# A change to a kernel

A Trainium2 kernel in raw Bass. Each change is traced through the code before it is run; then its result is given, and at the end why.

## The inputs

From the reference program:

~~~python
D_MODEL = 1024
BATCH = 1
SEQ = 512
DEPTH = 1
DEC_BATCH = 1
DEC_SEQ = 64
PAST_LEN = 256
CHUNK = 64
GLA_HEADS = 4
GLA_DK = 64
GLA_DV = 128
GLA_LOWRANK = 16
GLA_TAU = 16.0
GLA_BLOCK = 16
ATT_HEADS = 8
ATT_KV_HEADS = 2
ATT_HD = 64
IDX_HEADS = 4
IDX_DIM = 64
TOPK_MAX = 256
D_FF = 2816
EPS = 1e-6
GLA_QK = GLA_HEADS * GLA_DK
GLA_V = GLA_HEADS * GLA_DV
ATT_Q = ATT_HEADS * ATT_HD
ATT_KV = ATT_KV_HEADS * ATT_HD
MIX_WIDTH = GLA_V + ATT_Q
IN_WIDTH = 2 * GLA_QK + GLA_V + GLA_LOWRANK + GLA_V + ATT_Q + 2 * ATT_KV + IDX_HEADS * IDX_DIM + IDX_DIM + IDX_HEADS
kernel_name = 'hybrid_gla_dsa_macaron_stream_step'
_drawn_inputs = setup_inputs
def setup_inputs(seed: int = 0) -> dict:
    key = jax.random.key(seed)
    ks = iter(jax.random.split(key, 40))
    f32 = jnp.float32
    def nrm(shape, scale):
        return jax.random.normal(next(ks), shape, f32) * scale
    def gain(shape):
        return 1.0 + 0.02 * jax.random.normal(next(ks), shape, f32)
    D = D_MODEL
    return {
        'x_prompt': nrm((BATCH, SEQ, D), 1.0),
        'x_sample': nrm((DEC_BATCH, DEC_SEQ, D), 1.0),
        'c_prompt': nrm((BATCH, D), 1.0),
        'c_sample': nrm((DEC_BATCH, D), 1.0),
        'cache_k': nrm((DEPTH, DEC_BATCH, PAST_LEN, ATT_KV_HEADS, ATT_HD), 1.0),
        'cache_v': nrm((DEPTH, DEC_BATCH, PAST_LEN, ATT_KV_HEADS, ATT_HD), 1.0),
        'cache_idx_k': nrm((DEPTH, DEC_BATCH, PAST_LEN, IDX_DIM), 1.0),
        'state_gla': nrm((DEPTH, DEC_BATCH, GLA_HEADS, GLA_DK, GLA_DV), 0.5),
        'w_ada': nrm((DEPTH, D, 9 * D), 0.5 * D ** -0.5),
        'b_ada': nrm((DEPTH, 9 * D), 0.02),
        'g_ffn1': gain((DEPTH, D)),
        'w1_gate': nrm((DEPTH, D, D_FF), D ** -0.5),
        'w1_up': nrm((DEPTH, D, D_FF), D ** -0.5),
        'w1_down': nrm((DEPTH, D_FF, D), D_FF ** -0.5),
        'g_mix': gain((DEPTH, D)),
        'w_in': nrm((DEPTH, D, IN_WIDTH), D ** -0.5),
        'w_a2': nrm((DEPTH, GLA_LOWRANK, GLA_QK), GLA_LOWRANK ** -0.5),
        'b_a': nrm((DEPTH, GLA_QK), 0.1),
        'g_gla': gain((DEPTH, GLA_DV)),
        'g_q': gain((DEPTH, ATT_HD)),
        'g_k': gain((DEPTH, ATT_HD)),
        'w_out': nrm((DEPTH, MIX_WIDTH, D), MIX_WIDTH ** -0.5),
        'g_ffn2': gain((DEPTH, D)),
        'w2_gate': nrm((DEPTH, D, D_FF), D ** -0.5),
        'w2_up': nrm((DEPTH, D, D_FF), D ** -0.5),
        'w2_down': nrm((DEPTH, D_FF, D), D_FF ** -0.5),
        'g_out': gain((DEPTH, D)),
    }
def setup_inputs(seed=0):
    import zlib
    import numpy as np
    out = dict(_drawn_inputs(seed))
    spreads = {}
    factors = {'cache_k': 23.844,
     'state_gla': 3.783,
     'g_ffn1': 8.0,
     'g_gla': 179.603,
     'g_q': 200.0,
     'g_k': 25.048,
     'g_ffn2': 22.531,
     'g_out': 21.742,
     'cache_v': 8.0,
     'cache_idx_k': 6.005}
    for name, (base, spread) in spreads.items():
        noise = np.random.default_rng([zlib.crc32(name.encode()), seed]).standard_normal(out[name].shape)
        drawn = base * np.exp(spread * noise) if base else spread * noise
        out[name] = __import__('jax').numpy.asarray(drawn.astype(out[name].dtype))
    for name, factor in factors.items():
        out[name] = (out[name] * factor).astype(out[name].dtype)
    return out
~~~

## The kernel

This version passes the check below. Parts that the changes do not touch are left out, as marked.

~~~python
from contextlib import ExitStack
import numpy as np
import concourse.bass as bass
from concourse import mybir
ALU = mybir.AluOpType
ACT = mybir.ActivationFunctionType
F32 = mybir.dt.float32
F32R = mybir.dt.float32r
I32 = mybir.dt.int32
P = 128
D = 1024
KD = D // P
DFF = 2816
NF = DFF // P
NPROMPT = 512
NSAMPLE = 64
T = NPROMPT + NSAMPLE
HALF = T // 2
PAST = 256
LSAMPLE = PAST + NSAMPLE
CREDIT = 2
LAG = 4
SPARE = 2
GLA_HEADS, GLA_DK, GLA_DV, LOWRANK = 4, 64, 128, 16
CHUNK, NCHUNK = 64, T // 64
# ... lines 26 to 32 left out
TOPK_PROMPT = min(256, NPROMPT // 4)
# ... lines 34 to 38 left out
NZ = 21
# ... lines 40 to 45 left out
TILES = [(P * i, P, P * (i + 1), TOPK_PROMPT // 8) for i in range(4)] + [(NPROMPT, NSAMPLE, LSAMPLE, TOPK_SAMPLE // 8)]
# ... lines 47 to 56 left out
def program(nc, I, O):
    with ExitStack() as ctx:
        at = [-(-nc.sbuf_base // 64) * 64]
        def place(name, shape, dt=F32, offset=None):
            size = 4 * int(np.prod(shape[1:]))
            if offset is None:
                offset = at[0]
                at[0] += -(-size // 32) * 32
            return nc.alloc_sbuf_tensor_at(name, list(shape), dt, offset=offset)
        x = place("x", [P, KD, T])
# ... lines 67 to 73 stand in the diff
        sumsq = place("sumsq", [P, T])
        rstd = place("rstd", [P, T])
        tmp_a = place("tmp_a", [P, 2, T])
        tmp_b = place("tmp_b", [P, 2, T])
        cond_at = at[0]
        cond_all = place("cond_all", [P, 2, D])
        raw = place("raw", [P, 2, KD, P])
        w_hi = place("w_hi", [P, 2, KD, P], F32R)
        w_lo = place("w_lo", [P, 2, KD, P], F32R)
# ... lines 83 to 85 left out
        h_hi = place("h_hi", [P, KD, T + 2], F32R)
        h_lo = place("h_lo", [P, KD, T + 2], F32R)
        g_at = at[0]
        g_hi = place("g_hi", [P, NF, T], F32R)
        g_lo = place("g_lo", [P, NF, T], F32R)
# ... lines 91 to 138 left out
        mixed_lo = [place(f"mixed_lo{k}", [P, T], F32R, offset=where) for k, where in enumerate(
# ... lines 140 to 151 left out
        acc = ctx.enter_context(nc.psum_tensor("acc", [P, 4, 512], F32))
        aux = ctx.enter_context(nc.psum_tensor("aux", [P, 4, 512], F32))
        def sem(name):
            return ctx.enter_context(nc.semaphore(name))
        def accumulator(b):
            return acc[:, 2 * b:2 * b + 2, 0:HALF]
        def wide(b):
            return aux[:, 2 * b:2 * b + 2, 0:HALF]
        def qk_square(j):
            return (tmp_a[:, 0, :], tmp_a[:, 1, :], tmp_b[:, 0, :], tmp_b[:, 1, :], sumsq[:, :])[j]
# ... lines 162 to 168 stand in the diff
            return mixed_hi[:, k, :]
        def mix_lo(k):
            return mixed_lo[k][:, :]
        def halves(ap):
            return ap.rearrange("p (a n) -> p a n", a=2)
        small_in, x_in, mixer_in = sem("small_in"), sem("x_in"), sem("mixer_in")
        units_in = [sem(f"units_in{n}") for n in range(KD)]
        scond_zero, cond_in, cond_row_in, row_made, row_kept, last_square = (
            sem(n) for n in ("scond_zero", "cond_in", "cond_row_in", "row_made", "row_kept", "last_square"))
        raw_in = [sem(f"raw_in{n}") for n in range(2)]
        ada_in = [sem(f"ada_in{n}") for n in range(2)]
        rounded, split, used = sem("rounded"), sem("split"), sem("used")
# ... lines 181 to 183 left out
        shift_column, xs_rounded, xs_ready, late_used, late_out = (
            sem(n) for n in ("shift_column", "xs_rounded", "xs_ready", "late_used", "late_out"))
        consts_ready, sq_ready, sumsq_ready, ss_ready, rms_ready, rstd_ready, scaled, shifted, h_ready = (
            sem(n) for n in ("consts_ready", "sq_ready", "sumsq_ready", "ss_ready", "rms_ready", "rstd_ready",
                             "scaled", "shifted", "h_ready"))
        silu_ready, g_full, g_rounded, g_ready, x_part, x_added, square_made = (
            sem(n) for n in ("silu_ready", "g_full", "g_rounded", "g_ready", "x_part", "x_added", "square_made"))
# ... lines 191 to 214 left out
        FFN1, DOWN1, Z0, WOUT, FFN2, DOWN2 = np.cumsum([0, 2 * NF, 4 * KD, NZ, KD, 2 * NF]).tolist()
# ... lines 216 to 249 left out
        def _(sp):
# ... lines 251 to 253 left out
            def load_pair(p):
                for j in range(2):
                    sp.wait_ge(ada_step, p * 4 + (2 * j - 2 + SPARE))
# ... lines 257 to 283 left out
            sp.dma_start(gains[:, :, :], I["gains"]).then_inc(small_in, 16)
# ... lines 285 to 295 left out
            sp.wait_ge(used, Z0 + CREDIT)
# ... lines 297 to 328 left out
        def _(pool):
            pool.sem_inc(split, CREDIT)
# ... lines 331 to 350 left out
            def paired(first, count):
                with pool.Fori(0, count // 2) as i:
                    for s in range(2):
                        low_half(i * 2 + (first + s), (first + s) % 2)
# ... lines 355 to 360 left out
            pool.wait_ge(z_ready, NZ + SPARE)
# ... lines 362 to 369 left out
            for i in POOL_SCALED:
# ... lines 371 to 373 left out
                pool.tensor_tensor(o, o, gla_root[:, i, :].rearrange("p (h o) -> p h o", o=1).to_broadcast([P, GLA_HEADS, GLA_DV]),
                                   ALU.mult).then_inc(gla_pool_scaled, 1)
            paired(WOUT + 2, KD)
            ahead(FFN2, DOWN2, 0)
            pool.wait_ge(rstd_ready, 8)
            for n, k in enumerate(Y_POOL):
                pool.wait_ge(y_gained, n + 1)
                pool.tensor_tensor(y[:, k, :], y[:, k, :], rstd[:, :], ALU.mult).then_inc(y_pool_ready, 1)
        @block.scalar
        def _(act):
            steps = [0]
            for s in (z_ready, silu_ready):
                act.sem_inc(s, SPARE)
# ... lines 387 to 390 left out
            def round_unit(n, u, slot, nk=KD):
                act.wait_ge(raw_in[slot], n)
                act.wait_ge(used, u + 1)
                act.activation(w_hi[:, slot, 0:nk, :], raw[:, slot, 0:nk, :], ACT.Copy).then_inc(rounded, 1)
            def round_next(u, nk=KD):
                round_unit(16 * (u // 2 + 1), u, u % 2, nk)
            def rms(n):
                for half in range(2):
                    act.wait_ge(ss_ready, 2 * n + half + 1)
                    act.activation(rstd[:, HALF * half:HALF * (half + 1)], aux[:, half, 0:HALF], ACT.Sqrt, bias=eps,
                                   scale=1.0 / D).then_inc(rms_ready, 1)
            def unnormed(n, d):
                act.wait_ge(mod_ready, n)
                act.wait_ge(x_added, KD * (n - 1) + d + 1 + SPARE)
                for sample, cols in enumerate((slice(0, NPROMPT), slice(NPROMPT, T))):
                    ins = act.activation(h_hi[:, d, cols], x[:, d, cols], ACT.Copy, scale=mod[:, KD * (3 * n + 1) + d, sample:sample + 1])
                ins.then_inc(xs_rounded, 1)
            def last_squares(n):
                act.wait_ge(x_added, KD * n + SPARE)
                act.wait_ge(sumsq_ready, (KD - 1) * (n + 1) - 1 + SPARE)
# ... lines 411 to 416 stand in the diff
                    last_squares(n)
                    unnormed(n, KD - 1)
                rms(n)
# ... lines 420 to 425 stand in the diff
                            act.wait_ge(row_made, row + 1)
                            act.activation(start_row[:, row % 2, :], aux[:, 2 + row % 2, :], ACT.Copy).then_inc(row_kept, 1)
# ... lines 428 to 440 stand in the diff
                    ins.then_inc(shifted, 1)
            def ffn(n, first, down_first, next_size):
                done = NF * (n - 1)
                def silu(f):
# ... lines 445 to 466 stand in the diff
                        if s % 2 == 0:
                            silu(i * 2 + s // 2)
                for s in range(4):
                    round_next(down_first - 2 + s, KD if s < 2 else DOWN_PARTS[s % 2][1])
                    if s % 2 == 0:
                        silu(NF - 2 + s // 2)
                if n == 1:
                    for u in range(4 * KD - 2):
                        round_next(down_first + 2 + u, DOWN_PARTS[u % 2][1])
                        if u % 4 == 3:
                            unnormed(1, u // 4)
                else:
                    with act.Fori(0, KD // 2 - 1) as i:
# ... lines 480 to 482 left out
                    for q in range(6):
                        round_next(down_first + 4 * KD - 6 + q, DOWN_PARTS[q % 2][1])
                for s in range(2 if next_size else 0):
                    round_next(down_first + 4 * KD + s, next_size)
            act.wait_ge(cond_in, 16)
            act.wait_ge(scond_zero, 1)
            act.activation(scond[:, :, 0:2], cond[:, :, :], ACT.Silu).then_inc(cond_ready, 1)
            act.wait_ge(consts_ready, 2)
            for k in range(KD):
                act.wait_ge(x_in, 16)
                if k >= 2:
                    act.wait_ge(sumsq_ready, k - 1 + SPARE)
                if k < KD - 1:
                    act.activation(tmp_b[:, k % 2, :], x[:, k, :], ACT.Square).then_inc(sq_ready, 1)
                else:
                    for half in range(2):
                        cols = slice(HALF * half, HALF * (half + 1))
                        act.activation(tmp_b[:, 1, cols], x[:, k, cols], ACT.Square).then_inc(last_square, 1)
            norm(0, 0)
            act.wait_ge(cond_row_in, 16)
            act.activation(cond_all[:, :, :], cond_all[:, :, :], ACT.Silu).then_inc(cond_all_ready, 1)
            ffn(1, FFN1, DOWN1, KD)
            norm(1, 3 * KD)
            def kept_late(j):
                act.wait_ge(late_out, j + 1)
                for sample, cols in enumerate((slice(0, NPROMPT), slice(NPROMPT, T))):
                    ins = act.activation(z[:, j, cols], z[:, j, cols], ACT.Identity, bias=from_shift[:, j, sample:sample + 1])
                ins.then_inc(z_ready, 1)
            def kept_beside(j):
                act.wait_ge(used, Z0 + 2 + j + 1 + CREDIT)
                if j == 0:
                    act.activation(halves(z[HD:P, TWIN, :]), aux[0:HD, 0:2, 0:HALF], ACT.Copy)
                act.activation(halves(z[:, 2 + j, :]), wide(j), ACT.Copy).then_inc(z_ready, 1)
            def index_weights():
                act.wait_ge(iw_made, 1)
                act.activation(iw[:, 0:3, :], aux[:, 0, 0:96].rearrange("p (i n) -> p i n", i=3), ACT.Copy,
                               scale=(IDX_HEADS * HD) ** -0.5)
                act.activation(iw[0:NSAMPLE, 3, :], aux[0:NSAMPLE, 0, 96:128], ACT.Copy,
                               scale=(IDX_HEADS * HD) ** -0.5).then_inc(iw_ready, 1)
            def positive_logits(m):
# ... lines 523 to 526 left out
                act.activation(tmp_a[0:nq, m % 2, 0:nk], aux[0:nq, 1 + m % 3, 0:nk], ACT.Relu).then_inc(relu_ready, 1)
# ... lines 528 to 550 left out
            def values_by_token():
                act.wait_ge(v_turned, 1)
                act.activation(v_prompt[:, :, :], aux[:, 0, :].rearrange("p (i n) -> p i n", i=4), ACT.Copy).then_inc(v_ready, 1)
                act.activation(v_sample[0:NSAMPLE, 2, :], aux[0:NSAMPLE, 1, 0:P], ACT.Copy).then_inc(v_ready, 1)
# ... lines 555 to 558 left out
            def exponential(m):
# ... lines 560 to 565 left out
                act.activation(prob(m)[0:nq, 0:nk], prob(m)[0:nq, 0:nk], ACT.Exp, scale=-1.0,
                               bias=least[0:nq, m % 4:m % 4 + 1],
# ... lines 568 to 626 left out
            for u in range(4, NZ):
# ... lines 628 to 630 left out
                act.wait_ge(used, Z0 + u + 1 + CREDIT)
                act.activation(halves(z[:, u, :]), accumulator(u % 2),
                               ACT.Silu if GR <= u < GR + 4 else ACT.Copy).then_inc(z_ready, 1)
                between(u, 3)
            def kept_values(i):
                _, nt, _, _ = TILES[i]
                act.wait_ge(v_made, i + 1)
                act.activation(v_tok[0:nt, i, :], acc[0:nt, 0, :], ACT.Copy).then_inc(v_kept, 1)
            def kept_keys(i):
                _, nt, _, _ = TILES[i]
                act.wait_ge(k_made, i + 1)
                act.activation(k_tok[0:nt, i, :], acc[0:nt, 1, 0:2 * P], ACT.Copy).then_inc(k_kept, 1)
            def gla_out(i):
                _, nt, _, _ = TILES[i]
                act.wait_ge(inter_made, i + 1)
                act.activation(o_tok[0:nt, i, :].rearrange("p (b n) -> p b n", b=2), acc[0:nt, 0:2, 0:2 * P], ACT.Copy).then_inc(o_ready, 1)
# ... lines 647 to 659 left out
            for p in range(BESIDE_Z, PAIRS + 2):
                first, second = gla_steps(p)
                pair_begun(p)
                for s in first:
                    gla_step(s)
                pair_ended(p)
                if p == PAIRS - 1:
                    act.preload_act_table(ACT.Sqrt)
# ... lines 668 to 678 left out
            for d in range(KD):
                round_next(WOUT + 2 + d)
                if d < KD - 1:
                    unnormed(2, d)
            norm(2, 6 * KD)
            ffn(2, FFN2, DOWN2, 0)
            act.preload_act_table(ACT.Sqrt)
            rms(3)
            for k in Y_POOL:
                act.activation(y[:, k, :], x[:, k, :], ACT.Copy, scale=gains[:, 3, k:k + 1]).then_inc(y_gained, 1)
            for half in range(2):
                act.wait_ge(rstd_ready, 6 + half + 1)
                act.activation(aux[:, 2 + half, 0:HALF], rstd[:, HALF * half:HALF * (half + 1)], ACT.Copy).then_inc(rstd_kept, 1)
        @block.tensor
        def _(pe):
            pe.sem_inc(used, CREDIT)
            def product(u, slot, b, operand_hi, operand_lo, ks, first=True, last=True):
                pe.wait_ge(split, u + (1 + CREDIT))
                for n, k in enumerate(ks):
                    for m, (w, a) in enumerate(((w_hi, operand_hi), (w_hi, operand_lo), (w_lo, operand_hi))):
                        for half in range(2):
                            ins = pe.matmul(acc[:, 2 * b + half, 0:HALF], w[:, slot, n, :],
                                            a(k)[:, HALF * half:HALF * (half + 1)],
                                            start=first and n == 0 and m == 0, stop=last and n == len(ks) - 1 and m == 2)
                ins.then_inc(used, 1)
            def product_pair(u, arrived, before, hi, lo, place=acc, order=tuple(range(KD)), beside=None):
                for step in range(KD + LAG):
                    if beside and step == 3:
                        beside()
                    for b, at_k in ((0, step), (1, step - LAG)):
                        if not 0 <= at_k < KD:
                            continue
                        if at_k == 0:
                            pe.wait_ge(split, u + b + 1 + CREDIT)
                        if b == 0:
                            pe.wait_ge(arrived, before + at_k + 1)
                        k = order[at_k]
                        for m, (w, a) in enumerate(((w_hi, hi), (w_hi, lo), (w_lo, hi))):
                            for half in range(2):
                                ins = pe.matmul(place[:, 2 * b + half, 0:HALF], w[:, (u + b) % 2, k, :], a(k)[:, HALF * half:HALF * (half + 1)],
# ... lines 719 to 725 stand in the diff
                            continue
                        if k == 0:
# ... lines 728 to 744 stand in the diff
                for half in range(2):
                    pe.matmul(aux[:, half, 0:HALF], ones[:, :], sumsq[:, HALF * half:HALF * (half + 1)],
                              start=True, stop=False)
                for half in range(2):
                    pe.wait_ge(last_square, 2 * n + 1 + half)
                    pe.matmul(aux[:, half, 0:HALF], ones[:, :], tmp_b[:, 1, HALF * half:HALF * (half + 1)],
                              start=False, stop=True).then_inc(ss_ready, 1)
            def ffn(n, first, down_first):
                done = NF * (n - 1)
                def hidden(f):
                    pe.wait_ge(silu_ready, f + (done + SPARE))
                    product(f * 2 + first, first % 2, 0, tokens(h_hi), tokens(h_lo), range(KD))
                    pe.wait_ge(g_full, f + (done + SPARE))
                    product(f * 2 + (first + 1), (first + 1) % 2, 1, tokens(h_hi), tokens(h_lo), range(KD))
                pe.wait_ge(silu_ready, done + SPARE)
                pe.wait_ge(g_full, done + SPARE)
                if n == 1:
# ... lines 762 to 770 stand in the diff
                    pe.wait_ge(g_full if j else silu_ready, NF * n + SPARE)
                    for q, (k0, nk) in enumerate(DOWN_PARTS):
                        if j == 0:
                            pe.wait_ge(g_ready, NF * (n - 1) + k0 + nk + SPARE)
                        product(down_first + 4 * j + q, (down_first + q) % 2, j, tokens(g_hi), tokens(g_lo), range(k0, k0 + nk), q == 0, q == 3)
                with pe.Fori(1, KD // 2) as i:
                    for j in range(2):
                        pe.wait_ge(x_added, i * 2 + (2 * KD * (n - 1) + j - 1 + SPARE))
                        for q, (k0, nk) in enumerate(DOWN_PARTS):
                            product(i * 8 + (down_first + 4 * j + q), (down_first + q) % 2, j, tokens(g_hi), tokens(g_lo), range(k0, k0 + nk),
# ... lines 781 to 784 left out
            def start_columns(n):
                pe.wait_ge(row_kept, n + 1)
                pe.wait_ge(small_in, 48)
                pe.wait_ge(rms_ready, 2)
                if n >= 2:
                    pe.wait_ge(shift_ready, n - 1)
                for u in range(4):
                    ins = pe.matmul(aux[:, n % 2, 2 * u:2 * u + 2], start_row[:, n % 2, P * u:P * u + P], start_sum_of[:, :],
                                    start=True, stop=True)
                ins.then_inc(start_sum, 1)
            def start_rows(n):
                if n >= 2:
                    pe.wait_ge(row_kept, n - 1)
                for k in range(KD):
                    if k % (KD // 2) == 0:
                        pe.wait_ge(units_in[2 * n + k // (KD // 2)], 16)
                    group = slice(GROUP * (k % 4), GROUP * (k % 4) + GROUP)
                    ins = pe.matmul(aux[group, 2 + n % 2, :], scond[:, k, :], ada_units[:, n, k, :],
# ... lines 803 to 816 left out
            unnormed_pair(1, Z0)
            product_pair(Z0 + 2, h_ready, KD, tokens(h_hi), tokens(h_lo), aux)
            def index_weights():
                pe.wait_ge(z_ready, 4 + SPARE)
                pe.wait_ge(mixer_in, MIXER_LOADS)
                for n, (t0, nq, _, _) in enumerate(TILES[1:]):
                    ins = pe.transpose(aux[0:nq, 0, 32 * n:32 * n + 32], z[GA_ROW:GA_ROW + 32, GA, t0:t0 + nq],
# ... lines 824 to 842 left out
            def values_by_token():
                pe.wait_ge(z_ready, AV + 1 + SPARE)
# ... lines 845 to 847 left out
                pe.transpose(aux[0:NSAMPLE, 1, 0:P], z[:, AV, NPROMPT:T], ident).then_inc(v_turned, 1)
# ... lines 849 to 864 left out
            def pair_scores(p):
# ... lines 866 to 873 left out
                for kv in range(KV_HEADS):
                    rows = slice(HD * kv, HD * kv + HD)
                    keys = kT_sample[rows, :] if ti == SAMPLE else z[rows, AK, 0:nk]
                    pe.matmul(aux[0:nq, kv, 0:nk], z[rows, AQ + r, t0:t0 + nq], keys, start=True, stop=True).then_inc(s_made, 1)
# ... lines 878 to 891 left out
            def weigh(p):
# ... lines 893 to 898 left out
                last = -(-nk // P) - 1
# ... lines 900 to 950 left out
            for u in range(4, NZ):
                if u < 6:
                    pe.wait_ge(late_out, u - 3)
                else:
                    pe.wait_ge(z_ready, u - 1 + SPARE)
                pe.wait_ge(split, Z0 + u + 1 + CREDIT)
                for q in range(4):
# ... lines 958 to 963 left out
                    if q == 3:
                        ins.then_inc(used, 1)
# ... lines 966 to 995 left out
            def additions(i):
# ... lines 997 to 999 left out
                for n in chunks_of(i):
                    tokens = slice(CHUNK * (n % 2), CHUNK * (n % 2) + CHUNK)
# ... lines 1002 to 1060 left out
            def mixed(b, half, k, arrived, count):
                pe.wait_ge(split, WOUT + b + 1 + CREDIT)
# ... lines 1063 to 1077 left out
            def mixed_gla(b, half):
                for k in range(GLA_HEADS):
                    ins = mixed(b, half, k, mix_ready, 5 + GLA_HEADS * half + k)
                if half:
                    ins.then_inc(used, 1)
            pe.wait_ge(gla_in_ready, 2)
            pe.wait_ge(z_ready, NZ + SPARE)
            for p in range(BESIDE_Z, BARE):
                first, second = gla_steps(p)
# ... lines 1087 to 1094 left out
            for p in range(BARE, PAIRS):
                first, second = gla_steps(p)
# ... lines 1097 to 1128 left out
            with pe.Fori(1, KD // 2) as i:
                for j in range(2):
                    pe.wait_ge(x_added, i * 2 + (KD + j - 1 + SPARE))
                    product(i * 2 + (WOUT + j), (WOUT + j) % 2, j, mix_hi, mix_lo, range(KD))
            ffn(2, FFN2, DOWN2)
        @block.vector
        def _(vec):
            steps = [0]
            for s in (x_added, g_full, g_ready, ada_step, ada_kept, sumsq_ready):
                vec.sem_inc(s, SPARE)
# ... lines 1139 to 1144 left out
            def modulate(n, scale_at):
                wide = gains[:, n, :].rearrange("p (k o) -> p k o", o=1).to_broadcast([P, KD, 2])
                scales = mod[:, scale_at:scale_at + KD, :]
                vec.scalar_tensor_tensor(scales, scales, 1.0, wide, ALU.add, ALU.mult).then_inc(mod_ready, 1)
                vec.wait_ge(mod_ready, n)
            def half_gate(gate_at):
                gates = mod[:, gate_at:gate_at + KD, :]
                settle(vec.tensor_scalar(gates, gates, 0.5, None, ALU.mult))
            def norm_rstd(n):
                for half in range(2):
                    vec.wait_ge(rms_ready, 2 * n + half + 1)
                    part = rstd[:, HALF * half:HALF * (half + 1)]
                    vec.reciprocal(part, part).then_inc(rstd_ready, 1)
            def scaled_tile(n, k):
                vec.wait_ge(rstd_ready, 2 * n + 2)
                if k >= 3:
                    vec.wait_ge(h_ready, KD * n + k - 2)
                for s, cols in enumerate((slice(0, NPROMPT), slice(NPROMPT, T))):
                    ins = vec.scalar_tensor_tensor(scaled_x[k % 3][:, cols], x[:, k, cols], mod[:, KD * (3 * n + 1) + k, s:s + 1],
                                                   rstd[:, cols], ALU.mult, ALU.mult)
                ins.then_inc(scaled, 1)
            def low_tile(n, k, shift_at):
                vec.wait_ge(shifted, KD * n + k + 1)
                for s, cols in enumerate((slice(0, NPROMPT), slice(NPROMPT, T))):
                    ins = vec.scalar_tensor_tensor(h_lo[:, k, cols], scaled_x[k % 3][:, cols],
                                                   mod[:, shift_at + k, s:s + 1], h_hi[:, k, cols].bitcast(F32),
                                                   ALU.add, ALU.subtract)
                ins.then_inc(h_ready, 1)
            def norm(n, shift_at):
                for k in range(KD + 1):
                    if k < KD:
                        scaled_tile(n, k)
                    if k:
                        low_tile(n, k - 1, shift_at)
            def unnormed_low(n, d):
                vec.wait_ge(xs_rounded, KD * (n - 1) + d + 1)
                for sample, cols in enumerate((slice(0, NPROMPT), slice(NPROMPT, T))):
                    ins = vec.scalar_tensor_tensor(h_lo[:, d, cols], x[:, d, cols], mod[:, KD * (3 * n + 1) + d, sample:sample + 1],
                                                   h_hi[:, d, cols].bitcast(F32), ALU.mult, ALU.subtract)
                ins.then_inc(xs_ready, 1)
            def shift_columns(shift_at):
# ... lines 1186 to 1195 stand in the diff
                    vec.wait_ge(ada_in[j], p * 16 + 16)
                    for s in range(2):
                        vec.wait_ge(ada_step, p * 4 + (2 * j + s + SPARE))
                        vec.tensor_tensor_reduce(unused_products, halves(ada[:, j, :]), halves(cond_all[:, s, :]), 1.0, 0.0,
                                                 ALU.mult, ALU.add, ada_part[:, 2 * j + s:2 * j + s + 1]).then_inc(ada_step, 1)
                vec.wait_ge(ada_step, p * 4 + (4 + SPARE))
                units = mod[:, bass.ds(p * 2 + 2 * KD, 2), :].rearrange("p u s -> p (u s)")
                vec.tensor_tensor(units, units, ada_part, ALU.add).then_inc(ada_kept, 1)
            def add_out(d, b, count, made, squared, gate_at, last_chunk=False):
                vec.wait_ge(used, made)
                a = accumulator(b)
                for lo, hi, s, last in ((0, HALF, 0, 0), (HALF, NPROMPT, 0, 0), (NPROMPT, T, 1, 1)):
                    part = a[:, lo // HALF, lo % HALF:lo % HALF + hi - lo]
                    xs = x[:, bass.ds(d, 1), lo:hi].rearrange("p o n -> p (o n)")
                    gs = mod[:, bass.ds(d + gate_at, 1), s:s + 1].rearrange("p o n -> p (o n)")
                    ins = vec.scalar_tensor_tensor(xs, part, gs, xs, ALU.mult, ALU.add)
                    if last:
# ... lines 1213 to 1215 left out
                vec.wait_ge(x_added, count + (1 + SPARE))
# ... lines 1217 to 1219 left out
                if last_chunk:
                    for half in range(2):
                        xs = x[:, d, HALF * half:HALF * (half + 1)]
                        vec.tensor_tensor(tmp_b[:, b, HALF * half:HALF * (half + 1)], xs, xs, ALU.mult).then_inc(last_square, 1)
                    return
                xs = x[:, bass.ds(d, 1), :].rearrange("p o n -> p (o n)")
                vec.tensor_tensor(tmp_b[:, b, :], xs, xs, ALU.mult).then_inc(square_made, 1)
                vec.wait_ge(square_made, squared - (KD - 1) + 1)
                vec.wait_ge(sumsq_ready, squared + SPARE)
                vec.tensor_tensor(sumsq[:, :], sumsq[:, :], tmp_b[:, b, :], ALU.add).then_inc(sumsq_ready, 1)
            def zero_sumsq():
                settle(vec.memset(sumsq[:, :], 0.0))
            def ffn(n, added):
                down_first = DOWN1 if n == 1 else DOWN2
                done = NF * (n - 1)
                def hidden(f, up=accumulator(1)):
                    if n == 1:
                        pair(f)
                    vec.wait_ge(silu_ready, f + (done + 1) + SPARE)
                    vec.wait_ge(used, f * 2 + ((FFN1 if n == 1 else FFN2) + 2 + CREDIT))
# ... lines 1240 to 1256 stand in the diff
                    lo = g_lo[:, bass.ds(f, 1), :].rearrange("p o n -> p (o n)")
                    vec.tensor_copy(hi, tmp_a[:, 1, :]).then_inc(g_rounded, 1)
# ... lines 1259 to 1266 stand in the diff
                if n == 1:
                    vec.wait_ge(ada_kept, NF + SPARE)
                    modulate(1, 4 * KD)
                    shift_columns(3 * KD)
                half_gate(2 * KD if n == 1 else 8 * KD)
                zero_sumsq()
                squared = KD - 1 if n == 1 else 3 * (KD - 1)
                def added_chunk(i, j, last=False):
                    add_out(i * 2 + j, j, i * 2 + (added + j), i * 8 + (down_first + 4 * j + 4 + CREDIT),
                            i * 2 + (squared + j), 2 * KD if n == 1 else 8 * KD, last)
                for i in range(KD // 2 if n == 1 else 0):
                    for j in range(2):
                        if i < KD // 2 - 1:
                            pair(i * 2 + (NF + j))
                        added_chunk(i, j, i == KD // 2 - 1 and j == 1)
                        unnormed_low(1, 2 * i + j)
                if n == 2:
                    with vec.Fori(0, KD // 2 - 1) as i:
# ... lines 1285 to 1288 left out
            def start_mod(n):
                units = slice(2 * n, 2 * n + 2)
                scales = slice(KD + 2 * n, KD + 2 * n + 2)
                vec.wait_ge(start_sum, n + 1)
                added = mark(vec.tensor_tensor(mod[:, scales, :], mod[:, scales, :],
                                               aux[:, n % 2, 0:4].rearrange("p (u s) -> p u s", s=2), ALU.add))
                vec.tensor_tensor(mod[:, units, :], mod[:, units, :],
                                  aux[:, n % 2, 4:8].rearrange("p (u s) -> p u s", s=2), ALU.add).then_inc(shift_ready, 1)
                vec.wait_ge(vec_step, added)
                wide = gains[:, 0, units].rearrange("p (k o) -> p k o", o=1).to_broadcast([P, 2, 2])
                settle(vec.scalar_tensor_tensor(mod[:, scales, :], mod[:, scales, :], 1.0, wide, ALU.add, ALU.mult))
# ... lines 1300 to 1304 left out
            settle(vec.memset(sumsq[:, :], 0.0))
            for k in range(KD - 1):
                vec.wait_ge(sq_ready, k + 1)
                if k:
                    vec.wait_ge(sumsq_ready, k + SPARE)
                vec.tensor_tensor(sumsq[:, :], sumsq[:, :], tmp_b[:, k % 2, :], ALU.add).then_inc(sumsq_ready, 1)
# ... lines 1311 to 1317 left out
            norm(1, 3 * KD)
            for j in range(2):
                late(j, Z0 + j + 1 + CREDIT, z[:, j, :])
            vec.wait_ge(mixer_in, MIXER_LOADS)
            vec.wait_ge(z_ready, 4 + SPARE)
# ... lines 1323 to 1380 left out
            vec.wait_ge(z_ready, AQ + 4 + SPARE)
            vec.wait_ge(relu_ready, 4 * IDX_HEADS)
            tiles = [AK, AQ, AQ + 1, AQ + 2, AQ + 3]
            for j, n in enumerate(tiles):
                vec.tensor_tensor(qk_square(j), z[:, n, :], z[:, n, :], ALU.mult).then_inc(qk_sq, 1)
# ... lines 1386 to 1390 left out
            for j, n in enumerate(tiles):
                vec.wait_ge(qk_wide, j + 1)
                vec.scalar_tensor_tensor(halves(z[:, n, :]), halves(z[:, n, :]), gain_k if j == 0 else gain_sloped[:, j - 1:j],
                                         wide(j % 2), ALU.mult, ALU.mult).then_inc(qk_ready, 1)
            vec.wait_ge(qk_ready, 5)
            vec.tensor_copy(kT_sample[:, PAST:LSAMPLE], z[:, AK, NPROMPT:T]).then_inc(keys_joined, 1)
            def gla_inputs(part):
                q, k, scale = z[:, GQ:GQ + 2, :], z[:, GK:GK + 2, :], GLA_DK ** -0.5
                if part == 0:
                    vec.wait_ge(exp_ready, 5)
                    vec.wait_ge(z_ready, GV + SPARE)
# ... lines 1402 to 1408 left out
                else:
                    vec.wait_ge(vec_step, steps[0])
                    vec.scalar_tensor_tensor(q, q, scale, exp_q[:, :, :], ALU.mult, ALU.mult).then_inc(gla_in_ready, 1)
                    vec.tensor_tensor(k, k, exp_end[:, :, :], ALU.mult).then_inc(gla_in_ready, 1)
# ... lines 1413 to 1459 left out
            def gla_inverse():
# ... lines 1461 to 1465 left out
                for i in range(len(TILES)):
                    if i in VECTOR_SCALED:
# ... lines 1468 to 1470 left out
                        vec.tensor_tensor(o, o, root, ALU.mult).then_inc(gla_scaled, 1)
            def gla_finish(i):
                t0, nt, _, _ = TILES[i]
                vec.wait_ge(gla_turned, i + 1)
                vec.scalar_tensor_tensor(z[:, GV:GV + 4, t0:t0 + nt], aux[:, OUT_BANK[i], :].rearrange("p (h n) -> p h n", h=4)[:, :, 0:nt],
                                         gain_gla, z[:, GR:GR + 4, t0:t0 + nt], ALU.mult, ALU.mult).then_inc(gla_done, 1)
# ... lines 1477 to 1495 left out
            def attended(g):
# ... lines 1497 to 1499 left out
                vec.tensor_tensor(z[:, AQ:AQ + 4, t0:t0 + nq], aux[:, 2, :].rearrange("p (r q) -> p r q", r=4)[:, :, 0:nq],
                                  inverse_t[:, :, 0:nq], ALU.mult).then_inc(att_ready, 1)
# ... lines 1502 to 1523 left out
            for p in range(BESIDE_Z, PAIRS + 1):
                first, second = gla_steps(p)
# ... lines 1526 to 1530 left out
                for s in first:
# ... lines 1532 to 1557 left out
                    gla_finish(3)
                    gla_finish(SAMPLE)
            modulate(2, 7 * KD)
            shift_columns(6 * KD)
            zero_sumsq()
            def mixed_chunk(i, j, last=False):
                add_out(i * 2 + j, j, i * 2 + (KD + j), i * 2 + (WOUT + j + 1 + CREDIT), i * 2 + (2 * (KD - 1) + j),
                        5 * KD, last)
            for i in range(KD // 2):
                for j in range(2):
# ... lines 1568 to 1574 stand in the diff
            vec.wait_ge(rstd_kept, 2)
            for k in Y_VECTOR:
                vec.scalar_tensor_tensor(halves(y[:, k, :]), halves(x[:, k, :]), gains[:, 3, k:k + 1], wide(1),
                                         ALU.mult, ALU.mult).then_inc(y_ready, 1)
def constants():
    p = np.arange(P)
    out = np.zeros((P, NCONST), np.float32)
    def put(name, value, rows=P):
        a, w = CONST_AT[name]
        out[0:rows, a:a + w] = np.asarray(value, np.float32).reshape(rows, w)
# ... lines 1585 to 1597 left out
INPUTS = {
    "x": (P, KD, T), "cond": (P, KD, 2), "cond_row": (1, 2 * D), "b_ada": (P, 9 * KD, 2), "gains": (P, 4, KD), "small": (P, 6), "const": (P, NCONST),
    "w_ada_units": (KD // 2, P, KD, 4 * P), "w_ada_rows": (7 * KD, P, D), "w_in": (NZ, P, D), "w_a2": (LOWRANK, 2 * P),
    "w_out": (KD, P, D), "w1_gate": (NF, P, D), "w1_up": (NF, P, D), "w1_down": (KD, P, DFF),
    "w2_gate": (NF, P, D), "w2_up": (NF, P, D), "w2_down": (KD, P, DFF),
    "cache_kT": (P, PAST), "cache_ikT": (P, PAST), "cache_v": (P, 2, P), "state": (P, 2, GLA_DV),
}
OUTPUTS = {"yT": (P, KD, T), "kT": (P, T), "vT": (P, T), "ikT": (HD, T), "state_prompt": (P, 2, GLA_DV),
           "state_sample": (P, 2, GLA_DV)}
def laid_out(v):
# ... lines 1608 to 1620 left out
    out["gains"] = np.stack([by_partition(v[n][0]) for n in ("g_ffn1", "g_mix", "g_ffn2", "g_out")], axis=1)
# ... lines 1622 to 1645 left out
def kernel(**inputs):
# ... lines 1647 to 1650 left out
    made = {n: nc.dram_tensor(f"{n}_out", shape, F32, kind="ExternalOutput").ap() for n, shape in OUTPUTS.items()}
# ... lines 1652 to 1656 left out
    first, second = (r[n].transpose(1, 0, 2).reshape(1, 1, GLA_HEADS, GLA_DK, GLA_DV)
# ... lines 1658 to 1661 left out
~~~

## The check

Each version is built for the chip and then run in the instruction-level simulator with its race detector on. The run must end, and the outputs must be finite and agree with the reference within bounds. A version can fail by a data race, a semaphore race, a deadlock, NaN or inf, wrong values, a read of memory that it has not written, or a refusal by the build. The simulator fills memory that was never written with NaN and refuses most reads of bytes that still belong to an earlier tile. The race detector takes semaphore waits and drains, with what follows from them, as order. Queue order serves between TensorE's matmuls and transposes, except in the row-tile case below; on another engine it does not order a compute instruction's write after an earlier compute instruction's read, whatever the distance. It also counts as data races, when nothing orders them, two engines on one PSUM bank and 32-partition quadrant, reads included; two matmuls from different row tiles of one tiling mode into one bank and quadrant; and two Pool instructions in which different Q7 cores both read or both write the same 16 partitions, the cores being counted from each operand's start partition. A wait on an engine's compute instruction covers its earlier compute instructions. Most reads of SBUF or PSUM bytes last written under another tensor's name are refused, padding included.

## Change 1, to the kernel above

~~~diff
--- before.py
+++ after.py
@@ -67,7 +67,7 @@
         mod = place("mod", [P, 9 * KD, 2])
         gains = place("gains", [P, 4, KD])
         scalars = place("scalars", [P, 8])
-        from_shift = gains[:, 0, 0:4].rearrange("p (j s) -> p j s", j=2)
+        from_shift = gains[:, 0, :].rearrange("p (j s) -> p j s", j=4)
         eps, ada_part = scalars[:, 0:1], scalars[:, 4:8]
         ones = place("ones", [P, P])
         row_at = at[0]
@@ -162,7 +162,7 @@
         def prob(m):
             return (tmp_a, tmp_a, tmp_b, tmp_b)[m % 4][:, m % 2, :]
         unused_products = aux[:, 2:4, :]
-        scaled_x = tmp_a[:, 0, :], tmp_a[:, 1, :], sumsq[:, :]
+        scaled_x = tmp_b[:, 0, :], tmp_b[:, 1, :], sumsq[:, :]
         def tokens(a):
             return lambda k: a[:, k, 0:T]
         def mix_hi(k):
@@ -411,6 +411,12 @@
                 for half in range(2):
                     cols = slice(HALF * half, HALF * (half + 1))
                     act.activation(tmp_b[:, 1, cols], x[:, KD - 1, cols], ACT.Square).then_inc(last_square, 1)
+            def silu_late(f):
+                act.wait_ge(late_out, 2 * f + 3)
+                for sample, cols in enumerate((slice(0, NPROMPT), slice(NPROMPT, T))):
+                    ins = act.activation(tmp_a[:, 0, cols], tmp_a[:, 0, cols], ACT.Silu,
+                                         bias=from_shift[:, 2 * f, sample:sample + 1])
+                ins.then_inc(silu_ready, 1)
             def norm(n, shift_at):
                 act.preload_act_table(ACT.Sqrt)
                 if n:
@@ -420,6 +426,10 @@
                 first = Z0 if n == 1 else FFN2
                 if n:
                     round_next(first + 2)
+                if n == 2:
+                    act.preload_act_table(ACT.Silu)
+                    silu_late(0)
+                    round_next(first + 3)
                 for k in range(KD):
                     if n == 0:
                         for row in {0: (0, 1), 2: (2,), 6: (3,)}.get(k, ()):
@@ -428,13 +438,15 @@
                         if k < 2:
                             round_next(k)
                         act.wait_ge(shift_ready, k // 2 + 1)
-                    if n and k == 2:
+                    if n == 1 and k == 2:
                         round_next(first + 3)
+                    if n == 2 and k in (2, 4):
+                        round_next(first + 4 + (k - 2) // 2)
                     act.wait_ge(scaled, KD * n + k + 1)
                     if n and k < KD - 1:
                         act.wait_ge(late_used, (KD - 1) * (n - 1) + k + 1)
                     elif n:
-                        act.wait_ge(used, first + 2 + CREDIT)
+                        act.wait_ge(used, first + 2 * n + CREDIT)
                     for s, cols in enumerate((slice(0, NPROMPT), slice(NPROMPT, T))):
                         ins = act.activation(h_hi[:, k, cols], scaled_x[k % 3][:, cols], ACT.Identity,
                                              bias=mod[:, shift_at + k, s:s + 1])
@@ -445,22 +457,10 @@
                     act.wait_ge(used, f * 2 + (first + 1 + CREDIT))
                     act.wait_ge(g_full, f + (done + SPARE))
                     act.activation(halves(tmp_a[:, 0, :]), accumulator(0), ACT.Silu).then_inc(silu_ready, 1)
-                def silu_late():
-                    act.wait_ge(late_out, 3)
-                    for sample, cols in enumerate((slice(0, NPROMPT), slice(NPROMPT, T))):
-                        ins = act.activation(tmp_a[:, 0, cols], tmp_a[:, 0, cols], ACT.Silu,
-                                             bias=from_shift[:, 0, sample:sample + 1])
-                    ins.then_inc(silu_ready, 1)
-                def silu_beside():
-                    act.wait_ge(used, first + 3 + CREDIT)
-                    act.wait_ge(g_full, 1 + (done + SPARE))
-                    act.activation(halves(tmp_a[:, 0, :]), wide(0), ACT.Silu).then_inc(silu_ready, 1)
-                act.preload_act_table(ACT.Silu)
                 if n == 2:
-                    silu_late()
-                    round_next(first + 4)
-                    silu_beside()
-                    round_next(first + 5)
+                    silu_late(1)
+                else:
+                    act.preload_act_table(ACT.Silu)
                 with act.Fori(0 if n == 1 else 1, NF // 2 - 1) as i:
                     for s in range(4):
                         round_unit(i * 32 + 16 * ((first + s) // 2 + 2), i * 4 + (first + 2 + s), (first + s) % 2)
@@ -719,7 +719,7 @@
                                                 start=at_k == 0 and m == 0, stop=at_k == KD - 1 and m == 2)
                         if at_k == KD - 1:
                             ins.then_inc(used, 1)
-            def unnormed_pair(n, u):
+            def unnormed_pair(n, u, place=acc, last=True):
                 for step in range(KD + LAG):
                     for b, k in ((0, step), (1, step - LAG)):
                         if not 0 <= k < KD:
@@ -728,17 +728,19 @@
                             pe.wait_ge(split, u + b + 1 + CREDIT)
                             pe.wait_ge(x_added, KD * n - 1 + b + SPARE)
                             pe.wait_ge(shift_column, n)
+                            if place is aux:
+                                pe.wait_ge(rms_ready, 2 * n + 2)
                         if b == 0:
                             pe.wait_ge(xs_ready, KD * (n - 1) + k + 1)
                         for m, (w, a) in enumerate(((w_hi, h_hi), (w_hi, h_lo), (w_lo, h_hi))):
                             for half, cols in enumerate((slice(0, HALF), slice(HALF, T + 2))):
-                                ins = pe.matmul(acc[:, 2 * b + half, 0:HALF + 2 * half], w[:, (u + b) % 2, k, :], a[:, k, cols],
+                                ins = pe.matmul(place[:, 2 * b + half, 0:HALF + 2 * half], w[:, (u + b) % 2, k, :], a[:, k, cols],
                                                 start=k == 0 and m == 0, stop=k == KD - 1 and m == 2)
                         if k == KD - 1:
                             ins.then_inc(used, 1)
-                        elif b == 1:
+                        elif b == 1 and last:
                             ins.then_inc(late_used, 1)
-                    if step == LAG - 1:
+                    if step == LAG - 1 and place is acc:
                         mean_square(n)
             def mean_square(n):
                 pe.wait_ge(sumsq_ready, (KD - 1) * (n + 1) + SPARE)
@@ -762,9 +764,12 @@
                     product_pair(first, h_ready, 0, tokens(h_hi), tokens(h_lo), beside=last_row)
                     hidden(1)
                 else:
-                    unnormed_pair(2, first)
-                    product_pair(first + 2, h_ready, 2 * KD, tokens(h_hi), tokens(h_lo), aux)
-                with pe.Fori(1, NF // 2) as i:
+                    unnormed_pair(2, first, last=False)
+                    unnormed_pair(2, first + 2, aux)
+                    pe.wait_ge(late_out, 4)
+                    product_pair(first + 4, h_ready, 2 * KD, tokens(h_hi), tokens(h_lo))
+                    hidden(3)
+                with pe.Fori(n, NF // 2) as i:
                     for s in range(2):
                         hidden(i * 2 + s)
                 for j in range(2):
@@ -1186,10 +1191,10 @@
                 shifts = mod[:, shift_at:shift_at + KD, :]
                 settle(vec.tensor_copy(h_hi[:, :, T:T + 2], shifts))
                 vec.tensor_tensor(h_lo[:, :, T:T + 2], shifts, h_hi[:, :, T:T + 2].bitcast(F32), ALU.subtract).then_inc(shift_column, 1)
-            def late(j, made, out):
+            def late(j, made, out, place=acc, column=None):
                 vec.wait_ge(used, made)
-                vec.tensor_tensor(halves(out), accumulator(j), halves(rstd[:, :]), ALU.mult)
-                vec.tensor_copy(from_shift[:, j, :], acc[:, 2 * j + 1, HALF:HALF + 2]).then_inc(late_out, 1)
+                vec.tensor_tensor(halves(out), place[:, 2 * j:2 * j + 2, 0:HALF], halves(rstd[:, :]), ALU.mult)
+                vec.tensor_copy(from_shift[:, j if column is None else column, :], place[:, 2 * j + 1, HALF:HALF + 2]).then_inc(late_out, 1)
             def pair(p):
                 vec.wait_ge(ada_kept, p + SPARE)
                 for j in range(2):
@@ -1240,17 +1245,17 @@
                     vec.wait_ge(g_ready, f + done + SPARE)
                     vec.tensor_tensor(halves(tmp_a[:, 1, :]), halves(tmp_a[:, 0, :]), up, ALU.mult).then_inc(g_full, 1)
                     rounded_hidden(f)
-                def hidden_late():
-                    vec.wait_ge(h_ready, 3 * KD)
-                    late(0, FFN2 + 1 + CREDIT, tmp_a[:, 0, :])
-                    late(1, FFN2 + 2 + CREDIT, tmp_a[:, 1, :])
-                    vec.wait_ge(late_out, 4)
-                    vec.wait_ge(silu_ready, done + 1 + SPARE)
+                def hidden_late(f, place):
+                    vec.wait_ge(g_ready, done + f + SPARE)
+                    late(0, FFN2 + 2 * f + 1 + CREDIT, tmp_a[:, 0, :], place, 2 * f)
+                    late(1, FFN2 + 2 * f + 2 + CREDIT, tmp_a[:, 1, :], place, 2 * f + 1)
+                    vec.wait_ge(late_out, 2 * f + 4)
+                    vec.wait_ge(silu_ready, done + f + 1 + SPARE)
                     for sample, cols in enumerate((slice(0, NPROMPT), slice(NPROMPT, T))):
-                        ins = vec.scalar_tensor_tensor(tmp_a[:, 1, cols], tmp_a[:, 1, cols], from_shift[:, 1, sample:sample + 1],
+                        ins = vec.scalar_tensor_tensor(tmp_a[:, 1, cols], tmp_a[:, 1, cols], from_shift[:, 2 * f + 1, sample:sample + 1],
                                                        tmp_a[:, 0, cols], ALU.add, ALU.mult)
                     ins.then_inc(g_full, 1)
-                    rounded_hidden(0)
+                    rounded_hidden(f)
                 def rounded_hidden(f):
                     vec.wait_ge(g_full, f + (done + 1) + SPARE)
                     hi = g_hi[:, bass.ds(f, 1), :].rearrange("p o n -> p (o n)")
@@ -1259,8 +1264,9 @@
                     vec.wait_ge(g_rounded, f + (done + 1))
                     vec.tensor_tensor(lo, tmp_a[:, 1, :], hi.bitcast(F32), ALU.subtract).then_inc(g_ready, 1)
                 if n == 2:
-                    hidden_late()
-                    hidden(1, wide(1))
+                    hidden_late(0, acc)
+                    norm(2, 6 * KD)
+                    hidden_late(1, aux)
                 with vec.Fori(n - 1, NF // 2) as i:
                     for s in range(2):
                         hidden(i * 2 + s)
@@ -1568,7 +1574,6 @@
                     mixed_chunk(i, j, i == KD // 2 - 1 and j == 1)
                     unnormed_low(2, 2 * i + j)
             norm_rstd(2)
-            norm(2, 6 * KD)
             vec.wait_ge(stored, 16 * 5)
             ffn(2, 2 * KD)
             norm_rstd(3)
~~~

### Trace

1. Diff, hunk by hunk.
- `from_shift`: `gains[:, 0, 0:4]` as [P,2,2] becomes all 8 columns as [P,4,2].
- `scaled_x`: slots 0 and 1 move from `tmp_a` to `tmp_b`; slot 2 stays `sumsq`.
- act `norm`: `silu_late(f)` moves in. For n == 2 it rounds units first+2 to first+5, with silu 0 before the tile loop; the k = 7 wait becomes `first + 2 * n + CREDIT`.
- act `ffn`: the old late and beside silus leave; `silu_late(1)` opens n == 2.
- PE `unnormed_pair`: gains `place` and `last`; `late_used` is optional; there is a `rms_ready` wait for aux; `mean_square` runs only for acc.
- PE `ffn(2)`: two unnormed pairs (acc, aux), then a `product_pair` in acc, `hidden(3)`, and a loop from 2.
- vec `late`: gains `place` and `column`.
- vec `hidden_late(f, place)`: its opening `h_ready` wait is replaced by a `g_ready` wait.
- vec `ffn(2)`: `hidden_late(0, acc)`, `norm(2)`, `hidden_late(1, aux)`.
- vec tail: `norm(2, 6 * KD)` leaves the place between `norm_rstd(2)` and `ffn(2)`.

2. Constants. 2*NF = 44 and 4*KD = 32, so Z0 = 76, WOUT = 97, FFN2 = 105, DOWN2 = 149. `used` starts at 2, so it stands at 108 after unit 105, 109 after 106, 110 after 107, 111 after 108 and 113 after 110.

3. `from_shift` size and bytes: 8 floats make j=4, s=2, so columns 0..3 exist. `gains[:, 0, :]` is the g_ffn1 gain; its printed reader is `start_mod`, in the first norm. The writes come at the end of norm 1 and in ffn 2. The view is legal and nothing printed reads the old gain later.

4. `late_out` counts. Norm 1's two `late` calls give 1 and 2. `hidden_late(0)` gives 3 and 4, and `hidden_late(1)` gives 5 and 6. Act waits `2 * f + 3` = 3 and 5; vec waits `2 * f + 4` = 4 and 6; PE waits 4 before reusing acc. All agree.

5. Does act block itself in norm(2)? `round_next(107)` needs used 108, met by unit 105. `silu_late(0)` needs late_out 3, from vec after used 108. `round_next(108)` needs used 109, unit 106. At k = 2, unit 109 needs used 110, so unit 107, which PE finishes at step 7 of the aux pair. That pair's b = 1 start at step 4 needs split of 108, already rounded. At k = 4, unit 110 needs used 111, unit 108, and no h tile is needed for that. No cycle appears in the printed lines; the Pool's `ahead` is left out.

6. h_hi overwrite while PE still reads it. `late_used` gets 7 increments in norm 1 and, with `last=False` on the acc pair, 7 from the aux pair only. Act waits `7 + k + 1`, an increment raised by b == 1 on tile k, the last of four readers of that tile. k = 7 waits 105 + 4 + 2 = 111, both pairs complete. Closed by `late_used` and that `used` wait.

7. PSUM aux. The aux pair writes banks 0 to 3. Banks 0 and 1 hold the mean square, read by act's `rms(2)`; `pe.wait_ge(rms_ready, 2 * n + 2)` = 6 stands behind both reads. For acc, the next product pair waits late_out 4, which follows both acc reads of `late`. `hidden(3)` waits silu_ready 3+24 and then g_full 3+24. The loop from 2 continues with f = 4 and 5; vec's loop from 1 takes f = 2 and 3, first waiting used 4 + 105 + 4 = 113, exactly the pair's end.

8. `scaled_x` in `tmp_b`. Before norm n writes slot 0 or 1, PE must have read `tmp_b[:, 1, :]` for the mean square, and vec must have added `tmp_b[:, 0, :]` into sumsq. The chain sumsq_ready → `mean_square` → ss_ready → rms_ready → `rstd_ready` covers both, and `scaled_tile` waits `rstd_ready` 2n+2. Slot reuse at k >= 3 waits h_ready. No conflict.

9. What did the removed lines guard? Formerly vec ran `norm_rstd(2)`, then `norm(2)`, whose first act is `vec.wait_ge(rstd_ready, 2 * n + 2)`, and `hidden_late` opened with `vec.wait_ge(h_ready, 3 * KD)`. Both now fall after, or vanish before, the first `late`. The new vec order is:
- `vec.reciprocal(part, part).then_inc(rstd_ready, 1)`, twice, raising rstd_ready to 5 and 6;
- `vec.wait_ge(stored, 16 * 5)`;
- `vec.wait_ge(g_ready, done + f + SPARE)` = 24;
- `vec.wait_ge(used, made)` = 108;
- `vec.tensor_tensor(halves(out), place[...], halves(rstd[:, :]), ALU.mult)`.
The last one reads all of `rstd`, written by the two reciprocals just ahead on the same engine.

10. Does one of those waits imply the reciprocals have finished?
- g_ready 24 = 22 + 2 was reached at the end of ffn 1's hidden loop, long before.
- used 108 comes from PE's unit 105. Its waits are split 105+1+2, x_added, shift_column 2 and xs_ready up to 16. The vec increments there come from `add_out`, `shift_columns` and `unnormed_low`, all ahead of `norm_rstd(2)`. PE waits on rms_ready only for the aux pair, and rms_ready is act's write, not the reciprocal.
- `stored` counts output stores; its increments are in left-out SP lines. Five matches the outputs other than yT, none of which needs this rstd by the printed names.
- No printed settle or vec_step wait stands between. `half_gate` and `zero_sumsq` settle only after the hidden loop.

11. Is queue order enough? The Trainium skill's VectorE page says the per-op DRAIN does not make a same-engine read-after-write safe; a tail of the previous write was measured stale without a semaphore. The check counts only waits and drains as order outside TensorE. The kernel itself guards this pair elsewhere: `scaled_tile` waits rstd_ready before reading rstd, and norm 1's `late` follows `norm(1)`. Here the write by `reciprocal` on `rstd[:, 288:576]` (and 0:288) and the read by `late(0)` are unordered, on every schedule.

12. Remaining places. `late(1)` of f = 0 waits used 109, equally unrelated to rstd. By f = 1, `norm(2)` has waited rstd_ready 6, so only f = 0 is exposed. `tmp_a[:, 0]` rewritten at f = 1 waits g_ready 25, which follows the low half of f = 0 and thus vec's earlier reads. `silu_late` reads from_shift after late_out, raised by the copy behind the product.

13. Weighing. Counts, banks and the h_hi handover hold in the printed lines. The one fault is the lost order between the reciprocals of `norm_rstd(2)` and the rstd read in `late` under `hidden_late(0, acc)`. It does not depend on timing for a detector that goes by waits. The forecast is a data race on `rstd` in SBUF, with a small reservation for the unseen `stored` increments.

Verdict before the run: it fails with a data race (chance of passing: 6 in 100).

### Result

The version failed with a data race.

~~~text
RaceCondition: Single-core race (core 0)
READ(rstd_55) without proper synchronization with prior op WRITE(rstd_55) which is DVE instruction #888, but this READ is only synchronized with DVE instructions through #887.
Prior Instruction I-7616 : DVE Reciprocal wait:S[rms_ready]>=5 out=[dt.float32@rstd_55_set:[[576, 128], [1, 288]]] in=[dt.float32@rstd_55_set:[[576, 128], [1, 288]]]  update:S[rstd_ready]++1
Current Instruction I-7622 : DVE TensorTensor wait:S[used]>=108 out=[dt.float32@tmp_a_56_set:[[1152, 128], [1, 576]]] in=[dt.float32@acc_set:[[2048, 128], [512, 2], [1, 288]], dt.float32@rstd_55_set:[[576, 128], [1, 576]]] op=AluOpType.mult 
~~~

## Trying a fix

Steps 9 to 11 found it: the reciprocal #888, columns 0 to 287 of `rstd`, and the TensorTensor waiting only for used 108, ordered through #887. The repair must wait for rstd_ready 6, covering both halves, before `late` in `hidden_late`; the other printed `late` calls follow a norm's wait.

~~~diff
--- before.py
+++ after.py
@@ -1247,4 +1247,5 @@
                     rounded_hidden(f)
                 def hidden_late(f, place):
+                    vec.wait_ge(rstd_ready, 2 * n + 2)
                     vec.wait_ge(g_ready, done + f + SPARE)
                     late(0, FFN2 + 2 * f + 1 + CREDIT, tmp_a[:, 0, :], place, 2 * f)
~~~

With n = 2 the wait asks for 6, which the two reciprocals of `norm_rstd(2)` reach without needing anything from `late`, so both halves of `rstd` are written first and no cycle arises. The later count for f = 1 is already met. The printed counts for `used`, `late_out`, `silu_ready` and the aux banks agree. What remains is a second fault in left-out lines, such as the order of units in the Pool's `ahead`. Chance of passing: 86 in 100.

The patched version passed the check.

The run confirms that the added wait orders both reciprocals before `late(0, ...)`, that no second fault showed and that the left-out Pool lines brought no deadlock; the patched version was not run on a chip. The patch cures the fault. The same wait could stand right after `norm_rstd(2)`.

## Why change 1 failed

The deciding rule is the check's: outside TensorE it takes waits and drains as order, so Vector queue order alone does not order this read after the write. Before the change, `scaled_tile` had already waited `rstd_ready` 6, and the increments up to the dropped `h_ready` 24 lay behind that wait.

On a chip the case is unclear. The Trainium skill's VectorE page says same-engine read-after-write is unsafe without a semaphore, but also that one intervening op removed the staleness. The second reciprocal follows the named one; the second half has only waits between, and `used` 108 may hold the read long enough. Not run on a chip.

The trace in hindsight. The forecast of a data race was right. Steps 9 to 11 decided it.

Step 10 is false in one phrase: "PE waits on rms_ready only for the aux pair"; `start_columns` also has `pe.wait_ge(rms_ready, 2)`. Its list of unit 105's waits also leaves out `mean_square`, which runs inside that pair at step 3 and waits `sumsq_ready` and `last_square`, and the waits on `silu_ready` and `g_full` at `done + SPARE` in front of the pair. None of these waits follows from the reciprocals of `norm_rstd(2)`, so the finding stands.

The doubt about `stored` is settled: the message shows no synchronization with the first reciprocal, so those left-out increments gave no order. Step 5 left the Pool's `ahead` open; the patched version, which has the same rounding order, ran to its end without a deadlock.

To carry over. When a change moves a consumer ahead of a block on the same queue of an engine other than TensorE, list the waits that the block and the dropped lines supplied, and check that for each write the consumer reads at least one remaining wait or drain in front of it really follows from that write, here the reciprocals of `rstd`.
